# A change to a kernel

A Trainium2 kernel in raw Bass. Each change is traced through the code before it is run; then its result is given, and at the end why.

## The inputs

From the reference program:

~~~python
D_MODEL = 1024
BATCH = 1
SEQ = 256
DEPTH = 1
HEAD_DIM = 64
FOX_HEADS = 8
DIFF_HEADS = 4
FOX_WIDTH = FOX_HEADS * HEAD_DIM
DIFF_WIDTH = DIFF_HEADS * 2 * HEAD_DIM
MIX_WIDTH = FOX_WIDTH + DIFF_WIDTH
IN_WIDTH = 3 * FOX_WIDTH + FOX_HEADS + 3 * DIFF_WIDTH
D_FF = ((8 * D_MODEL // 3 + 255) // 256) * 256
BLOCK_Q = 128
EPS = 1e-6
PLE_DIM = 256
SGU_CHUNK = 128
SGU_GROUPS = 8
SGU_WIDTH = D_MODEL
SGU_GROUP_DIM = SGU_WIDTH // SGU_GROUPS
ATT_HEADS = 16
ATT_WIDTH = ATT_HEADS * HEAD_DIM
MOBA_BLOCK = 256
MOBA_TOPK = 3
Q_CHUNK = 64
REL_BUCKETS = 32
REL_MAX_DIST = 1024
D_FF_2 = 4 * D_MODEL
SPLITS = (SGU_WIDTH, SGU_WIDTH, ATT_WIDTH, ATT_WIDTH, ATT_WIDTH, D_MODEL, D_MODEL)
IN_COLS = sum(SPLITS)
_gather_blocks = jax.vmap(jax.vmap(lambda blocks, idx: blocks[idx]))
_drawn_inputs = setup_inputs
def setup_inputs(seed=0):
    out = dict(first_inputs(seed))
    for name, value in second_inputs(seed + 1).items():
        if name != "x":
            out[name + "_2"] = value
    return out
def setup_inputs(seed=0):
    import zlib
    import numpy as np
    out = dict(_drawn_inputs(seed))
    spreads = {}
    factors = {'ln1_g': 8.0,
     'ln2_g': 8.0,
     'b_f': 8.0,
     'fox_qk_g': 8.0,
     'diff_qk_g': 8.0,
     'diff_lam': 3.128,
     'diff_norm_g': 25.732,
     'ln_v_g_2': 41.912,
     'ln_v_b_2': 64.0,
     'norm_ple_g_2': 200.0,
     'norm_mix_g_2': 8.0,
     'b_sgu_spatial_2': 8.0,
     'rel_bias_2': 27.093,
     'norm_ffn_g_2': 8.0,
     'p_2': 8.0,
     'w_ple_gate_2': 8.0,
     'w_ple_proj_2': 8.0}
    for name, (base, spread) in spreads.items():
        noise = np.random.default_rng([zlib.crc32(name.encode()), seed]).standard_normal(out[name].shape)
        drawn = base * np.exp(spread * noise) if base else spread * noise
        out[name] = __import__('jax').numpy.asarray(drawn.astype(out[name].dtype))
    for name, factor in factors.items():
        out[name] = (out[name] * factor).astype(out[name].dtype)
    return out
~~~

## The kernel

This version passes the check below. Parts that the changes do not touch are left out, as marked.

~~~python
from contextlib import ExitStack
from math import exp as _exp
import numpy as np
import concourse.bass as bass
from concourse import mybir
F32 = mybir.dt.float32
F32R = mybir.dt.float32r
ALU = mybir.AluOpType
ACT = mybir.ActivationFunctionType
AX = mybir.AxisListType.X
P = 128
D = 1024
S = 256
TB = S // P
KC = D // P
HD = 64
FOX, DIFF, MOBA = 8, 4, 16
GATE = HD + FOX
W = 512
DFF = 2816
DFF2 = 4096
EPS = 1e-6
MASKED = -1e30
BUCKETS = 32
LAM_INIT = 0.8 - 0.6 * _exp(0.0)
SKEW = 384
RAW, SPL = 5, 3
C_ID, C_MASK, C_ALIBI, C_HOT = 0, 128, 384, 1408
C_ALL = C_HOT + SKEW
V_LN1, V_B1, V_LN2, V_MIX, V_FFN, V_PLE, V_BS, V_QK, V_DN = 0, 8, 24, 32, 40, 48, 56, 64, 68
V_ALL = 69
V_EARLY = V_LN2
V_C = V_ALL + 3
PAIRS = FOX // 2 + DIFF + MOBA // 2
FOX_P, DIFF_P = FOX // 2, DIFF
BETWEEN = {"fox": (2, 1, 2, 1, 2), 1: (2, 1, 2, 1, 1), 2: (3, 1, 1, 0, 1), 3: (2, 0, 2, 0, 1),
           "diff": (2, 0, 1, 0, 1), 7: (1, 0, 1, 0, 2),
           "moba": (2, 0, 1, 0, 1), 8: (2, 0, 1, 0, 0), 15: (2, 1, 1, 1, 1)}
def kind_of(u):
    return "fox" if u < FOX_P else "diff" if u < FOX_P + DIFF_P else "moba"
def plan():
    tiles, slabs, order = [], [], []
    def tile(name, n, chunks, operand, width=W):
        tiles.append(dict(name=name, n=n, K=chunks, operand=operand, width=width))
        return len(tiles) - 1
    def slab(T, weight, col, k0, chunks=4, width=W):
        s = len(slabs)
        slabs.append(dict(weight=weight, row=k0 * P, chunks=chunks, col=col, cols=width))
        return [("piece", dict(T=T, k=k0 + j, slab=s, off=j * width, first=j == 0, last=j == chunks - 1))
                for j in range(chunks)]
    def whole(name, n, weight, col, operand, width=W):
        T = tile(name, n, KC, operand, width)
        return slab(T, weight, col, 0, 4, width) + slab(T, weight, col, 4, 4, width) + [("evac", T)]
    def long(name, n, weight, operand, chunks):
        T = tile(name, n, chunks, operand)
        out = []
        for k0 in range(0, chunks, 4):
            out += slab(T, weight, n * W, k0, min(4, chunks - k0))
        return out + [("evac", T)]
    def halves(name, weight, col, operand, ahead, between, after=()):
        Ts = [tile(name, n, KC, operand) for n in range(2)]
        out = slab(Ts[0], weight, col, 0) + ahead + slab(Ts[1], weight, col + W, 0) + between
        for n, T in enumerate(Ts):
            out += slab(T, weight, col + n * W, 4) + [("evac", T)] + (after[n] if after else [])
        return out
    def insert(items, *at):
        out = list(items)
        for pos, steps in sorted(at, reverse=True, key=lambda x: x[0]):
            out[pos:pos] = steps
        return out
    def attention(us, filler, late=()):
        filler = list(filler)
        def fill(n):
            out = []
            while n > 0 and filler:
                it = filler.pop(0)
                out.append(it)
                n -= it[0] in ("piece", "ada")
            while filler and filler[0][0] not in ("piece", "ada"):
                out.append(filler.pop(0))
            return out
# ... lines 82 to 100 left out
    def turns(kind, n, pairs):
        return [("turn", (kind, n, h)) for h in pairs]
    def parts(kind, n, pairs):
        return [("part", (kind, n, h)) for h in pairs]
    ada = [("ada", j) for j in range(3 * KC)]
    fox = [tile("fox", n, KC, "h") for n in range(2)]
    def column(j):
        return [("col", j), ("part0", j)]
    def rows(j):
        return [("chunk", j), ("rows", j)]
# ... lines 111 to 113 left out
    for j in range(KC):
        slabs.append(dict(weight="w_in", row=j * P, chunks=1, col=0, cols=2 * W))
        pair = [("piece", dict(T=fox[n], k=j, slab=j, off=n * W, first=n == 0, last=n == 1)) for n in range(2)]
        if j < KC - 2:
# ... lines 118 to 133 left out
    tail += insert(fill, *[(j, [ada[10 + j]]) for j in range(8)])
    order += [("scores", 0), ("heads", 1), ("lam", 0)] + tail[:3]
    tail = tail[3:]
    order += attention(list(range(FOX_P + DIFF_P)), tail, ada[18:20] + [("grow", 0)])
    order += [("diffnorm", 0)] + ada[20:21] + turns("diff", 0, (0, 1)) + ada[21:22]
    order += slab(wo[0], "w_out", 0, 4) + [("evac", wo[0])]
    order += insert(slab(wo[1], "w_out", W, 4), (1, [("sums", (1, 0))])) + [("evac", wo[1]), ("sums", (1, 1))] + ada[22:24]
    order += [("mod", 2), ("norm", 1)]
    order += turns("norm", 1, (0, 1)) + parts("norm", 1, (0, 1)) + turns("norm", 1, (2, 3)) + parts("norm", 1, (2, 3))
    late = []
# ... lines 144 to 170 left out
    most = slab(wo[0], "w_out_2", 0, 0) + slab(wo[1], "w_out_2", W, 0)
    order += attention(list(range(FOX_P + DIFF_P, PAIRS)), gates, most[:3])
    order += [("merge", 1)] + most[3:6] + turns("merge", 1, (0, 1)) + most[6:]
    order += slab(wo[0], "w_out_2", 0, 4) + [("evac", wo[0])]
    order += insert(slab(wo[1], "w_out_2", W, 4), (2, [("sums", (3, 0)), *turns("norm", 3, (0, 1))]))
    order += [("evac", wo[1]), ("sums", (3, 1)), ("norm", 3)]
    order += halves("ff1", "w_ff1_2", 0, "h", turns("norm", 3, (2, 3)), [])
    turns2 = [turns("hid2", n, (0, 1)) for n in range(DFF2 // W)]
    for n in range(2, DFF2 // W):
        now = whole("ff1", n, "w_ff1_2", n * W, "h")
        order += insert(now, (4, turns2[n - 1] if n > 2 else turns2[0] + turns2[1]))
    order += insert(long("ff2", 0, "w_ff2_2", "hid", DFF2 // P), (4, turns2[-1]), (10, [("pT", 0)]))
    order += insert(long("ff2", 1, "w_ff2_2", "hid", DFF2 // P), (6, [("sums", (4, 0)), *turns("norm", 4, (0, 1))]))
    for n in (0, 1):
        order += long("ple_proj", n, "w_ple_proj_2", "p", 2) + [[("sums", (4, 1)), ("norm", 4)], []][n]
# ... lines 186 to 206 left out
TILES, SLABS, ORDER, TURNS = plan()
assert [p["slab"] for kind, p in ORDER if kind == "piece" and p["first"]] == list(range(len(SLABS)))
LAST_SLAB = {p["T"]: p["slab"] for kind, p in ORDER if kind == "piece"}
STREAM = [it for it in ORDER if it[0] in ("split", "ada", "chunk")]
STREAM_AT = {it: n for n, it in enumerate(STREAM)}
def transfers(it):
    return 2 if it[0] == "chunk" else 1
def spread(ap, n):
    return bass.AP(tensor=ap.tensor, offset=ap.offset, ap=[list(d) for d in ap.ap] + [[0, n]])
def backwards(ap):
    d = [list(x) for x in ap.ap]
    step, n = d[-1]
    return bass.AP(tensor=ap.tensor, offset=ap.offset + step * (n - 1), ap=d[:-1] + [[-step, n]])
def twice(ap):
    d = [list(d) for d in ap.ap]
    return bass.AP(tensor=ap.tensor, offset=ap.offset, ap=[d[0], [0, TB], d[1]])
def slabs_before(step, operand):
    n = 0
    for it in ORDER:
        if it == step:
            return n
        if it[0] == "piece" and it[1]["last"] and TILES[it[1]["T"]]["operand"] == operand:
            n = it[1]["slab"] + 1
    raise ValueError(step)
def turned_head(u, i):
    k = kind_of(u)
    if k == "fox":
        return 2 * u + i
    if k == "diff":
        return FOX + u - FOX_P
    return FOX + DIFF + 2 * (u - FOX_P - DIFF_P) + i
def pair_of_turned(j):
    if j < FOX:
        return j // 2
    if j < FOX + DIFF:
        return FOX_P + j - FOX
    return FOX_P + DIFF_P + (j - FOX - DIFF) // 2
def build(nc, A, out):
    ctx = ExitStack()
    with ctx:
        def sem(name):
            return ctx.enter_context(nc.semaphore(name))
        def sb(name, shape, dt=F32, where=None):
            return (where or ctx).enter_context(nc.sbuf_tensor(name, shape, dt))
        PS = ctx.enter_context(nc.psum_tensor("PS", [P, 8, W], F32))
        skew = nc.dram_tensor("skew_dram", [MOBA, SKEW], F32, kind="Internal")
        raw = sb("raw", [P, RAW, 4 * W])
        whi = sb("whi", [P, SPL, 4 * W], F32R)
        wlo = sb("wlo", [P, SPL, 4 * W], F32R)
        hT = sb("hT", [P, 2, KC, S], F32R)
        qT = sb("qT", [P, 2, 2, S], F32R)
        gk = ExitStack()
        kT = sb("kT", [P, 2, 2, S], F32R, gk)
        gk.close()
        pin = sb("pin", [P, TB, W])[:, :, 0:2 * P]
        x = sb("x", [P, TB, D])
        con = sb("con", [P, C_ALIBI])
        identr = sb("identr", [P, P], F32R)
        col = sb("col", [P, V_C + KC])
        cond32 = sb("cond32", [P, KC, 32])
        sel = sb("sel", [P, 1])
        lam = sb("lam", [P, 6])
        expo = sb("expo", [P, 16])
        mod = sb("mod", [P, 3, W])
        nmax = sb("nmax", [P, 2 * PAIRS, TB])
        lsum = sb("lsum", [P, 2 * PAIRS, TB])
        rinv = sb("rinv", [P, 2 * PAIRS, TB])
        nss = sb("nss", [P, 6, TB, 2])
        nrs = sb("nrs", [P, 6, TB])
        nrs2 = sb("nrs2", [P, 6, TB])
        ident = con[:, C_ID:C_ID + P]
        mask = con[:, C_MASK:C_MASK + 2 * P]
        g = ExitStack()
        tok1 = sb("tok1", [P, 6, TB, W], F32, g)
        sq = sb("sq", [P, TB, W], F32, g)
        gg = ExitStack()
        aff1 = sb("aff1", [P, 2, S], F32, gg)
        gg.close()
        mixT = sb("mixT", [P, 2, KC, S], F32R, g)
        alibi = sb("alibi", [P, DIFF, 2 * P], F32, g)
        AB = sb("AB", [P, 4, KC], F32, g)
        wfg = tok1[:, 5].rearrange("p t w -> p (t w)")[:, 0:KC * GATE].rearrange("p (k h) -> p k h", k=KC)
        wfgs = sb("wfgs", [P, 2, KC, GATE], F32R, g)
        bf = sb("bf", [GATE, 1], F32, g)
        fgt = sb("fgt", [GATE, 4, S], F32, g)
        ones = sb("ones", [GATE, S], F32, g)
        valT = sb("valT", [P, S], F32, g)
        cumq = sb("cumq", [P, TB, FOX], F32, g)
        ncum = sb("ncum", [P, 2, S], F32R, g)
        hss = sb("hss", [P, 4, TB * 8], F32, g)
        hrs = sb("hrs", [P, 4, TB * 8], F32, g)
        dss = sb("dss", [P, TB * DIFF], F32, g)
        drs = sb("drs", [P, TB * DIFF], F32, g)
        od = tok1[:, 1]
        g1row = tok1[:, 0].rearrange("p t w -> p (t w)")
        gg = ExitStack()
        vec = sb("vec", [V_ALL, P], F32, gg)
        crow = sb("crow", [KC, P], F32, gg)
        lamb = sb("lamb", [P, 4, HD], F32, gg)
        lprod = sb("lprod", [P, 2, HD], F32, gg)
        cond = sb("cond", [P, 2, KC], F32, gg)
        hot = sb("hot", [BUCKETS + 1, SKEW], F32, gg)
        table = sb("table", [BUCKETS + 1, MOBA], F32, gg)
        relrow = sb("relrow", [MOBA, SKEW], F32, gg)
        gg.close()
        gg = ExitStack()
        _ = sb("setup_space", [P, 1472], F32, gg)
        xn1 = sb("xn1", [P, TB, D], F32, gg)
        gg.close()
        gg = ExitStack()
        _ = sb("relrow_space", [P, 1024], F32, gg)
        sc1 = sb("sc1", [P, 2, 2, 3 * P], F32, gg)
        pt1 = sb("pt1", [P, 2, 3 * P], F32, gg)
        mcum = sb("mcum", [P, 2, 3 * P], F32, gg)
        gg.close()
        g.close()
        g = ExitStack()
        hidT1 = sb("hidT1", [P, 2, DFF // P, S], F32R, g)
        hid1 = sb("hid1", [P, 2, TB, W], F32, g)
        th1 = sb("th1", [P, TB, W], F32, g)
        xnb = sb("xnb", [P, TB, D], F32, g)
        affb = sb("affb", [P, 4, S], F32, g)
        g2row = sb("g2row", [P, D], F32, g)
        tmpb = affb[:, :, :].rearrange("p c s -> p (c s)").rearrange("p (t w) -> p t w", t=TB)
        g.close()
        g = ExitStack()
        tok2 = sb("tok2", [P, 3, TB, D], F32, g)
        ub = sb("ub", [P, TB, D], F32, g)
        vb = sb("vb", [P, TB, D], F32, g)
        toep = sb("toep", [P, MOBA, 2 * P], F32, g)
        sc2 = sb("sc2", [P, 2, 2, 3 * P], F32, g)
        pt2 = sb("pt2", [P, 2, 3 * P], F32, g)
        wsT = sb("wsT", [P, 8, P], F32, g)
        ws = sb("ws", [P, 8, P], F32, g)
        th2 = ws[:, :, :].rearrange("p g s -> p (g s)").rearrange("p (t w) -> p t w", t=TB)
        ybT = wsT[:, 0:2, :].rearrange("p g s -> p (g s)")
        bn = sb("bn", [P, TB, 2, 6], F32, g)
        mv = sb("mv", [P, TB, 2], F32, g)
        vrs = sb("vrs", [P, TB], F32, g)
        lngb = toep[:, 0:8, :].rearrange("p h k -> p (h k)").rearrange("p (a d) -> p a d", a=2)
        g.close()
        g = ExitStack()
        hid2 = sb("hid2", [P, 2, TB, W], F32, g)
        gg = ExitStack()
        hidT2 = sb("hidT2", [P, 2, DFF2 // P, S], F32R, gg)
        gg.close()
        pp = sb("pp", [P, TB, D], F32, g)
        gfin = sb("gfin", [P, D], F32, g)
        fin = sb("fin", [P, TB, D], F32, g)
        thp = sb("thp", [P, 2, TB, W], F32, g)
        pT = qT[:, :]
        g.close()
        raw_in = [sem(f"raw_in{i}") for i in range(RAW)]
        hi_made = sem("hi_made")
        lo_made = sem("lo_made")
        rows_done = sem("rows_done")
        ada_used = sem("ada_used")
        gemm_done = sem("gemm_done")
        cond_in = sem("cond_in")
        early_in = sem("early_in")
        early_ps = sem("early_ps")
        early_col = sem("early_col")
        first_done = sem("first_done")
        vec_in = sem("vec_in")
        x_in = sem("x_in")
        setup_in = sem("setup_in")
        late_bias_in = sem("late_bias_in")
        rows_ps = sem("rows_ps")
        row_in = sem("row_in")
        col_ps = sem("col_ps")
        sel_made = sem("sel_made")
        ab0_made = sem("ab0_made")
        aff_made = sem("aff_made")
        part_hi = sem("part_hi")
        part_lo = sem("part_lo")
        sums0_made = sem("sums0_made")
        gate_w_in = sem("gate_w_in")
        alibi_in = sem("alibi_in")
        c_ps = sem("c_ps")
        c_col = sem("c_col")
        vec_ps = sem("vec_ps")
        col_made = sem("col_made")
        cond_th = sem("cond_th")
        cond_made = sem("cond_made")
        zeroed = sem("zeroed")
        rel_ps = sem("rel_ps")
        rel_row = sem("rel_row")
        rel_out = sem("rel_out")
        rel_in = sem("rel_in")
        table_set = sem("table_set")
        lam_dot = sem("lam_dot")
        lam_exp = sem("lam_exp")
        lam_made = sem("lam_made")
        mod_in = sem("mod_in")
        mod_T = sem("mod_T")
        ab_made = sem("ab_made")
        g_ps = sem("g_ps")
# ... lines 404 to 487 left out
        def slab_view(t, slot, s):
            m = SLABS[s]
            return t[:, slot, 0:m["chunks"] * m["cols"]]
        def home(s):
            return (s // 2 % SPL, s % 2) if s < KC else ((s - KC // 2) % SPL, 0)
        def split_view(t, s):
            slot, half = home(s)
            return t[:, slot, half * 2 * W:half * 2 * W + SLABS[s]["chunks"] * SLABS[s]["cols"]]
        def slabs_under(s):
            slot, half = home(s)
            under = [e for e in range(s) if home(e)[0] == slot and (e >= KC or s >= KC or home(e)[1] == half)]
            return under[-1] + 1 if under else 0
        def landed(eng, it):
            n = STREAM_AT[it]
            eng.wait_ge(raw_in[n % RAW], 16 * sum(transfers(STREAM[m]) for m in range(n % RAW, n + 1, RAW)))
            return n % RAW
        def bank0(T):
            return 2 * (T % 2)
        def tile_ps(T):
            return PS[:, bank0(T):bank0(T) + TB, 0:TILES[T]["width"]]
        def complete(eng, T):
            if T == 0:
                eng.wait_ge(first_done, 1)
            else:
                eng.wait_ge(gemm_done, LAST_SLAB[T] + 1)
        def by_rows(T):
            return TILES[T]["name"] in ("w_out", "ple") and TILES[T]["n"] == 1
        def rows_complete(eng, T, t):
            if by_rows(T) and t == 0:
                eng.wait_ge(rows_done, 1 if TILES[T]["name"] == "w_out" else 2)
            else:
                complete(eng, T)
# ... lines 520 to 533 left out
        def turn_bank(q):
            return 4 + (q % 4 if q >= 2 else q % 2)
        def chunk_bank(j):
            return 6 + j % 2
        def row_of(j):
            return mod[:, 0, j % 2 * 256:(j % 2 + 1) * 256]
        def turn_of(key):
            kind, n, h = key
# ... lines 542 to 546 left out
            if kind == "diff":
                return od[:, :, c], ((od_made, 1),), mixT, 4 + 2 * h
            if kind == "merge":
                return tok2[:, 0, :, n * W + h * 2 * P:n * W + (h + 1) * 2 * P], ((merged, n + 1),), hT, 4 * n + 2 * h
            if kind == "hid":
                return hid1[:, n % 2, :, c], ((hid_in, n + 1),), hidT1, 4 * n + 2 * h
            return hid2[:, n % 2, :, c], ((hid2_in, n + 1),), hidT2, 4 * n + 2 * h
        def is_affine(key):
            return key[0] == "norm" and key[1] == 1
        def affine(key):
            h = 2 * (key[2] % 2)
            return affb[:, h:h + 2, :]
        def gain_of(key, c):
            kind, n, h = key
            if kind == "norm" and n >= 2:
                v = (V_MIX, V_FFN, V_PLE)[n - 2] + 2 * h + c
                return col[:, v:v + 1]
            if kind == "diff":
                return col[:, V_ALL + 2:V_ALL + 3]
            return 0.5 if kind == "merge" else None
        def heads_of(u):
            k = kind_of(u)
            if k == "moba":
                c = (u - FOX_P - DIFF_P) * P
                return tok2[:, 0, :, c:c + P], tok2[:, 1, :, c:c + P], 0.125, 1.0, (tok2_in, 4)
            j = 0 if k == "fox" else 3
            c = (u if k == "fox" else u - FOX_P) * P
            gq, gk = (V_ALL, V_QK + 1) if k == "fox" else (V_ALL + 1, V_QK + 3)
            return (tok1[:, j, :, c:c + P], tok1[:, j + 1, :, c:c + P],
                    col[:, gq:gq + 1], col[:, gk:gk + 1], (qk_ready, 2 if k == "fox" else 4))
        def scores_sb(u):
            return (sc2 if kind_of(u) == "moba" else sc1)[:, u % 2]
        def probs_T(u):
            return pt2 if kind_of(u) == "moba" else pt1
        def heads_bank(u):
            return 7 if kind_of(u) == "moba" else 4
        def probs_bank(u, n):
            return (4, 6)[n] if kind_of(u) == "moba" else 6
        def grow_bank(i):
            return (5, 6)[i]
        def squares_of(n, t, h):
            if n in (3, 4):
                return mod[:, t, :]
            return (None, xnb, xnb, None, None, fin)[n][:, t, h * W:(h + 1) * W]
        NSETUP = 6
        NROWS = 10
        QB = ((0, P), (P, 3 * P))
        block = ctx.enter_context(nc.Block())
        @block.sync
        def _(sp):
            sp.dma_start(crow[:, :], A["c"].rearrange("a (r q) -> (a r) q", q=P)).then_inc(cond_in, 16)
            sp.dma_start(con[:, C_ID:C_ID + P], A["constants"][:, C_ID:C_ID + P]).then_inc(cond_in, 16)
            for n, it in enumerate(STREAM):
                if it == ("chunk", 0):
# ... lines 601 to 611 left out
                elif it == ("split", 2):
                    for r in (0, HD):
                        sp.dma_start(wfg[:, :, r:r + FOX], A["w_in"][0, :, 3 * W:3 * W + FOX].rearrange("(c p) h -> p c h", p=P)
                                     ).then_inc(gate_w_in, 16)
                if n >= RAW:
                    kind, i = STREAM[n - RAW]
                    if kind == "ada":
                        sp.wait_ge(ada_used, i - KC + 1)
# ... lines 620 to 623 left out
                if it[0] == "chunk":
                    dst = raw[:, n % RAW, :].rearrange("p (k a c) -> p k a c", k=KC, a=2)
                    for a in range(2):
                        c = a * D + it[1] * P
                        sp.dma_start(dst[:, :, a, :], A["w_ada"][0, :, c:c + P].rearrange("(k p) c -> p k c", p=P)
                                     ).then_inc(raw_in[n % RAW], 16)
                    continue
                if it[0] == "ada":
                    pack, k = divmod(it[1], KC)
                    w, dst = A["w_ada"], raw[:, n % RAW, :]
                    src = w[0, k * P:(k + 1) * P, pack * 4 * W:(pack + 1) * 4 * W]
                else:
                    m = SLABS[it[1]]
                    src = A[m["weight"]][0, m["row"]:m["row"] + m["chunks"] * P,
                                         m["col"]:m["col"] + m["cols"]].rearrange("(c p) n -> p c n", p=P)
                    dst = slab_view(raw, n % RAW, it[1]).rearrange("p (c n) -> p c n", c=m["chunks"])
                sp.dma_start(dst, src).then_inc(raw_in[n % RAW], 16)
            for n in range(2 * TB):
                t, h = divmod(n, 2)
# ... lines 643 to 647 left out
        def _(pe):
            reader = {}
            def take(*banks):
                for b in banks:
                    for s, v in reader.pop(b, ()):
                        pe.wait_ge(s, v)
            def products(out_ap, pairs):
                for n, (a, b) in enumerate(pairs):
                    last = pe.matmul(out_ap, a, b, start=(n == 0), stop=(n == len(pairs) - 1))
                return last
# ... lines 658 to 677 left out
            def operand(T, k, t):
                name = TILES[T]["operand"]
                big = hidT1 if TILES[T]["K"] == DFF // P else hidT2
                src = {"h": hT, "mix": mixT, "p": pT, "hid": big}[name]
                return src[:, 0, k, t * P:(t + 1) * P], src[:, 1, k, t * P:(t + 1) * P]
            for it in ORDER:
# ... lines 684 to 694 left out
                    def product(k, off, t):
                        wh = split_view(whi, s)[:, off:off + width]
                        wl = split_view(wlo, s)[:, off:off + width]
                        ah, al = operand(T, k, t)
                        o = PS[:, bank0(T) + t, 0:width]
                        end = k == TILES[T]["K"] - 1
                        pe.matmul(o, ah, wh, start=(k == 0), stop=False)
                        pe.matmul(o, ah, wl, start=False, stop=False)
                        return pe.matmul(o, al, wh, start=False, stop=end)
# ... lines 704 to 721 left out
                elif kind == "cond":
                    pe.wait_ge(cond_in, 32)
                    pe.transpose(PS[:, 5, 0:KC], crow[:, :], ident[0:KC, 0:KC]).then_inc(c_ps, 1)
                    reader[5] = [(c_col, 1)]
                elif kind == "early":
                    pe.wait_ge(early_in, 32)
                    take(5)
                    pe.transpose(PS[:, 5, 0:V_EARLY], vec[0:V_EARLY, :], ident[0:V_EARLY, 0:V_EARLY]).then_inc(early_ps, 1)
                    reader[5] = [(early_col, 1)]
                elif kind == "rows":
# ... lines 732 to 736 left out
                    for k in range(KC):
                        r = 32 * (k % 4)
                        last = pe.matmul(PS[r:r + 32, b, 0:256], cond32[:, k, :], raw[:, slot, k * 256:(k + 1) * 256],
                                         start=k < 4, stop=k >= 4)
                    last.then_inc(rows_ps, 1)
                    reader[b] = [(row_in, i + 1)]
                elif kind == "xT":
# ... lines 744 to 747 left out
                    for t in range(TB):
                        pe.transpose(PS[:, b, t * P:(t + 1) * P], xn1[:, t, i * P:(i + 1) * P], ident)
                    reader[b] = [(aff_made, i + 1)]
                elif kind == "col":
                    pe.wait_ge(row_in, i + 1)
                    if i == 0:
                        pe.wait_ge(sel_made, 1)
                    for a in range(2):
                        last = pe.matmul(PS[:, chunk_bank(i), S + a:S + a + 1], row_of(i)[:, a * P:(a + 1) * P], sel[:, :],
                                         start=True, stop=True)
                    last.then_inc(col_ps, 1)
                elif kind == "vectors":
                    pe.wait_ge(vec_in, 16 * NROWS)
                    take(5)
                    pe.transpose(PS[:, 5, 0:V_ALL], vec[:, :], ident[0:V_ALL, 0:V_ALL]).then_inc(vec_ps, 1)
                    reader[5] = [(col_made, 1)]
                elif kind == "relbias":
# ... lines 765 to 769 left out
                elif kind == "ada":
# ... lines 771 to 774 left out
                    for j in range(4):
                        last = pe.matmul(PS[32 * j:32 * j + 32, 7, :], cond32[:, k, :],
                                         raw[:, slot, j * W:(j + 1) * W], start=(k == 0), stop=(k == KC - 1))
                    if k == KC - 1:
                        reader[7] = [(mod_in, pack)]
                    last.then_inc(ada_used, 1)
                elif kind == "mod":
                    for n, pk in enumerate((1, 2)):
                        pe.wait_ge(mod_in, pk)
                        take(4 + n)
                        for c in range(4):
                            last = pe.transpose(PS[:, 4 + n, c * P:(c + 1) * P], mod[:, pk, c * P:(c + 1) * P], ident)
                    last.then_inc(mod_T, 1)
                    reader[4] = reader[5] = [(ab_made, 1)]
                elif kind == "grow":
# ... lines 790 to 792 left out
                    for j in range(2):
                        r = 32 * (2 * i + j)
                        last = pe.matmul(PS[:, b + j, :], ident[:, r:r + 1].to_broadcast([P, P]), mod[:, 1 + i, :],
                                         start=True, stop=True)
                    last.then_inc(g_ps, 1)
                    reader[b] = reader[b + 1] = [((g1_row, g2_row)[i], 1)]
                elif kind == "turn":
# ... lines 800 to 805 left out
                    for c in range(2):
                        for t in range(TB):
                            o = c * S + t * P
                            last = pe.transpose(PS[:, b, o:o + P], src[:, t, c * P:(c + 1) * P], ident)
                    last.then_inc(turned, 1)
                    reader[b] = [(turn_lo, q + 1)]
# ... lines 812 to 822 left out
                elif kind == "cum":
                    take(5)
                    pe.wait_ge(cum_made, 1)
                    for t in range(TB):
                        last = pe.transpose(PS[:, 5, t * FOX:(t + 1) * FOX], fgt[0:FOX, 3, t * P:(t + 1) * P],
                                            ident[0:FOX, 0:FOX])
                    last.then_inc(cumq_ps, 1)
                    reader[5] = [(cumq_in, 1)]
                elif kind == "heads":
# ... lines 832 to 835 left out
                    for n, src in enumerate((q, k)):
                        for t in range(TB):
                            last = pe.transpose(PS[:, b, n * S + t * P:n * S + (t + 1) * P], src[:, t, :], ident)
                    last.then_inc(heads_ps, 1)
                    reader[b] = [(heads_lo, i + 1)]
                elif kind == "scores":
# ... lines 842 to 848 left out
                    for t, (c0, c1) in enumerate(QB):
                        picks = kind_of(u) == "fox"
                        for m, (qp, kp) in enumerate(((0, 0), (0, 1), (1, 0))):
                            for n, r in enumerate(rows):
                                last = pe.matmul(PS[:, 5 + n, c0:c1], qT[r, slot, qp, t * P:(t + 1) * P],
                                                 kT[r, slot, kp, 0:c1 - c0], start=m == 0, stop=m == 2 and not picks)
                                if (t, m) == (1, 2) and not picks:
                                    last.then_inc(score_ps, 1)
                        for part in range(2 * picks):
                            for n, r in enumerate(rows):
                                pick = identr[r, n * HD + 2 * u + n:n * HD + 2 * u + n + 1].to_broadcast([HD, P])
                                last = pe.matmul(PS[:, 5 + n, c0:c1], pick, ncum[r, part, 0:c1 - c0], start=False,
                                                 stop=part == 1)
# ... lines 862 to 865 left out
                elif kind == "probsT":
# ... lines 867 to 877 left out
                    for m, c in enumerate((0, P, 2 * P)):
                        last = pe.transpose(PS[:, probs_bank(u, n), m * P:(m + 1) * P], src[:, n, c:c + P], ident)
                    last.then_inc(probs_ps, 1)
                    reader[probs_bank(u, n)] = [(probs_sb, j + 1)]
# ... lines 882 to 911 left out
                elif kind == "back":
# ... lines 913 to 915 left out
                    for t in range(TB):
                        last = pe.transpose(PS[:, 4, t * P:(t + 1) * P], ybT[:, t * P:(t + 1) * P], ident)
                    last.then_inc(back_ps, 1)
                    reader[4] = [(yb_in, m + 1)]
                elif kind == "spatial":
                    pe.wait_ge(ws_low, 1)
                    take(4, 5)
                    for gr in range(8):
                        last = pe.transpose(PS[:, 4 + gr // 4, (gr % 4) * P:(gr % 4 + 1) * P], ws[:, gr, :], ident)
                    last.then_inc(ws_ps, 1)
                    reader[4] = reader[5] = [(ws_T, 1)]
# ... lines 927 to 937 left out
                elif kind == "pT":
                    pe.wait_ge(p_in, 16)
                    take(4)
                    for c in range(2):
                        for t in range(TB):
                            last = pe.transpose(PS[:, 4, c * S + t * P:c * S + (t + 1) * P],
                                                pin[:, t, c * P:(c + 1) * P], ident)
                    last.then_inc(p_ps, 1)
                    reader[4] = [(p_lo, 1)]
        @block.scalar
        def _(act):
# ... lines 949 to 952 left out
            def squares(n, h):
                if n == 1:
                    act.wait_ge(rel_out, 16)
                if n in (3, 4):
                    act.wait_ge(sums_made, 4 * (n - 1) + 2 * h)
                for t in range(TB):
                    act.wait_ge(x_done, 2 * (2 * n - 2 + h) + t + 1)
                    act.activation(squares_of(n, t, h), x[:, t, h * W:(h + 1) * W], ACT.Square,
                                   accum_out=nss[:, n, t, h:h + 1]).then_inc(sums_made, 1)
            for it in ORDER:
                kind, i = it
                if kind == "split":
                    slot = landed(act, it)
                    if slabs_under(i):
                        act.wait_ge(gemm_done, slabs_under(i))
                    act.activation(split_view(whi, i), slab_view(raw, slot, i), ACT.Copy).then_inc(hi_made, 1)
                elif kind == "sums0":
                    act.wait_ge(x_in, 16)
                    act.activation(xn1[:, 0, :], x[:, 0, :], ACT.Square, accum_out=nss[:, 0, 0, 0:1]).then_inc(sums0_made, 1)
                elif kind == "rows":
                    act.wait_ge(rows_ps, i + 1)
# ... lines 974 to 979 left out
                elif kind == "cond":
                    act.wait_ge(c_col, 1)
                    act.activation(cond[:, 0, :], col[:, V_C:V_C + KC], ACT.Tanh, scale=0.5).then_inc(cond_th, 1)
                elif kind == "setup":
                    act.wait_ge(zeroed, 1)
                    act.wait_ge(gate_w_in, 32)
                    act.activation(wfgs[:, 0], wfg[:, :, :], ACT.Copy).then_inc(wfg_hi, 1)
                elif kind == "lam":
                    act.wait_ge(lam_dot, 1)
                    act.activation(lam[:, 2:4], lam[:, 0:2], ACT.Exp).then_inc(lam_exp, 1)
                elif kind == "grow":
                    act.wait_ge(g_ps, i + 1)
# ... lines 992 to 996 left out
                elif kind == "norm" and i < 2:
                    act.wait_ge(norm_rs, i + 1)
                    act.activation((xn1, xnb)[i][:, 0, :], x[:, 0, :], ACT.Copy, scale=nrs[:, i, 0:1]).then_inc(xn_act, 1)
                elif kind == "part" or kind == "turn" and not is_affine(i):
                    q = TURNS[i]
# ... lines 1002 to 1030 left out
                elif kind == "heads":
                    u, slot = i, i % 2
                    _, _, gq, gk, _ = heads_of(u)
                    act.wait_ge(heads_ps, u + 1)
                    if u >= 2:
                        act.wait_ge(score_ps, 2 * (u - 1))
                    act.activation(qT[:, slot, 0, :], PS[:, heads_bank(u), 0:S], ACT.Copy, scale=gq)
                    act.activation(kT[:, slot, 0, :], PS[:, heads_bank(u), S:2 * S], ACT.Copy, scale=gk).then_inc(heads_hi, 1)
                elif kind == "scores":
                    sc = scores_sb(i)
                    for n in range(2):
                        a = 2 * i + n
                        for t, (c0, c1) in enumerate(QB):
                            act.wait_ge(smax, 2 * a + t + 1)
                            act.activation(sc[:, n, c0:c1], sc[:, n, c0:c1], ACT.Exp, bias=nmax[:, a, t:t + 1],
                                           scale=-1.0, accum_out=lsum[:, a, t:t + 1]).then_inc(exp_done, 1)
                elif kind == "probsT":
                    u, n = i
# ... lines 1049 to 1053 left out
                elif kind == "values":
                    u, kd = i, kind_of(i)
                    act.wait_ge(value_ps, u + 1)
                    if kd == "fox":
# ... lines 1058 to 1060 left out
                        act.wait_ge(value_in, u + 1)
                        act.activation(mixT[:, 0, u, :], valT[:, :], ACT.Copy).then_inc(mix_hi, 1)
                    elif kd == "moba":
                        m = u - FOX_P - DIFF_P
# ... lines 1065 to 1084 left out
                elif kind == "evac":
                    T = i
                    name, n, width = TILES[T]["name"], TILES[T]["n"], TILES[T]["width"]
                    ps, cols = tile_ps(T), slice(n * W, (n + 1) * W)
                    rs, half_rs = nrs, nrs2
                    def rows(out, func, factor, n):
                        act.wait_ge(norm_rs, n + 1)
                        for t in range(TB):
                            last = act.activation(out[:, t, :], PS[:, bank0(T) + t, :], func, scale=factor[:, n, t:t + 1])
                        return last
# ... lines 1095 to 1140 left out
        def _(dve):
            own = [0]
            def then(ins):
                ins.then_inc(dve_step, 1)
                own[0] += 1
                dve.wait_ge(dve_step, own[0])
            def whole(t):
                return t.bitcast(F32)
            dve.memset(table[BUCKETS:BUCKETS + 1, :], MASKED).then_inc(table_set, 1)
            for it in ORDER:
                kind, i = it
                if kind == "split":
                    slot = landed(dve, it)
                    dve.wait_ge(hi_made, i + 1)
                    if slabs_under(i):
                        dve.wait_ge(gemm_done, slabs_under(i))
                    dve.tensor_tensor(split_view(wlo, i), slab_view(raw, slot, i),
                                      whole(split_view(whi, i)), ALU.subtract).then_inc(lo_made, 1)
                elif kind == "cond":
                    dve.wait_ge(c_ps, 1)
                    dve.tensor_copy(col[:, V_C:V_C + KC], PS[:, 5, 0:KC]).then_inc(c_col, 1)
                    dve.tensor_reduce(sel[:, :], ident[:, 0:P:32], AX, ALU.add).then_inc(sel_made, 1)
                    dve.wait_ge(c_col, 1)
                    dve.wait_ge(cond_th, 1)
                    then(dve.scalar_tensor_tensor(out=cond[:, 1, :], in0=cond[:, 0, :], scalar=1.0,
                                                  in1=col[:, V_C:V_C + KC], op0=ALU.add, op1=ALU.mult))
                    dve.tensor_scalar(cond32[:, :, :], spread(cond[:, 1, :], 32), 0.5, None, ALU.mult
                                      ).then_inc(cond_made, 1)
                elif kind == "early":
                    dve.wait_ge(early_ps, 1)
                    dve.tensor_copy(col[:, 0:V_EARLY], PS[:, 5, 0:V_EARLY]).then_inc(early_col, 1)
                    dve.wait_ge(early_col, 1)
                    dve.tensor_scalar(col[:, V_B1 + KC:V_LN2], col[:, V_B1 + KC:V_LN2], 1.0, None, ALU.add
                                      ).then_inc(ab0_made, 1)
                elif kind == "sums0":
                    dve.wait_ge(x_in, 16)
                    dve.tensor_tensor_reduce(xn1[:, 1, :], x[:, 1, :], x[:, 1, :], 1.0, 0.0, ALU.mult, ALU.add,
                                             nss[:, 0, 1, 0:1]).then_inc(sums0_made, 1)
                elif kind == "col":
                    b = chunk_bank(i)
                    dve.wait_ge(col_ps, i + 1)
                    dve.wait_ge(ab0_made, 1 + i)
                    dve.tensor_scalar(AB[:, 1, i:i + 1], PS[:, b, S:S + 1], col[:, V_B1 + i:V_B1 + i + 1], None, ALU.add)
                    dve.scalar_tensor_tensor(out=AB[:, 0, i:i + 1], in0=PS[:, b, S + 1:S + 2],
                                             scalar=col[:, V_B1 + KC + i:V_B1 + KC + i + 1],
                                             in1=col[:, V_LN1 + i:V_LN1 + i + 1], op0=ALU.add, op1=ALU.mult
                                             ).then_inc(ab0_made, 1)
                    dve.wait_ge(ab0_made, 2 + i)
# ... lines 1189 to 1195 left out
                elif kind == "vectors":
                    dve.wait_ge(vec_ps, 1)
                    then(dve.tensor_copy(col[:, V_LN2:V_ALL], PS[:, 5, V_LN2:V_ALL]))
                    dve.tensor_scalar(col[:, V_ALL:V_ALL + 1], col[:, V_QK:V_QK + 1], HD ** -0.5, None, ALU.mult)
                    dve.tensor_scalar(col[:, V_ALL + 1:V_ALL + 2], col[:, V_QK + 2:V_QK + 3], HD ** -0.5, None, ALU.mult)
                    dve.tensor_scalar(col[:, V_ALL + 2:V_ALL + 3], col[:, V_DN:V_DN + 1], 1.0 - LAM_INIT, None,
                                      ALU.mult).then_inc(col_made, 1)
                elif kind == "setup":
                    dve.wait_ge(cond_in, 32)
                    dve.tensor_copy(identr[:, :], ident)
                    dve.memset(ones[:, :], 1.0)
                    dve.wait_ge(gate_w_in, 32)
                    dve.wait_ge(wfg_hi, 1)
                    dve.tensor_tensor(wfgs[:, 1], wfg[:, :, :], whole(wfgs[:, 0]), ALU.subtract).then_inc(wfg_lo, 1)
                elif kind == "lam":
                    dve.wait_ge(setup_in, 16 * NSETUP)
                    for n in range(2):
                        last = dve.tensor_tensor_reduce(lprod[:, n, :], lamb[:, 2 * n, :], lamb[:, 2 * n + 1, :],
                                                        1.0, 0.0, ALU.mult, ALU.add, lam[:, n:n + 1])
                    last.then_inc(lam_dot, 1)
                    dve.wait_ge(lam_exp, 1)
                    dve.scalar_tensor_tensor(out=lam[:, 4:5], in0=lam[:, 2:3], scalar=LAM_INIT, in1=lam[:, 3:4],
                                             op0=ALU.add, op1=ALU.subtract).then_inc(lam_made, 1)
                elif kind == "relbias":
                    dve.wait_ge(rel_ps, 1)
                    dve.tensor_copy(relrow[:, :], PS[0:MOBA, 4, 0:SKEW]).then_inc(rel_row, 1)
                elif kind == "ada" and i % KC == KC - 1:
                    pack = i // KC
                    dve.wait_ge(ada_used, i - KC + 1)
                    dve.wait_ge(late_bias_in, 16 * 4)
                    dve.tensor_tensor(mod[:, pack, :], PS[:, 7, :], mod[:, pack, :], ALU.add).then_inc(mod_in, 1)
                elif kind == "mod":
                    dve.wait_ge(mod_T, 1)
                    def columns(b, j0):
                        return PS[:, b, :].rearrange("p (c j r) -> p j c r", c=4, j=4)[:, j0:j0 + 2, :, 0]
                    dve.tensor_copy(AB[:, 3, :].rearrange("p (j c) -> p j c", j=2), columns(4, 2))
                    dve.scalar_tensor_tensor(out=AB[:, 2, :].rearrange("p (j c) -> p j c", j=2), in0=columns(5, 0),
                                             scalar=1.0,
                                             in1=col[:, V_LN2:V_LN2 + KC].rearrange("p (j c) -> p j c", j=2),
                                             op0=ALU.add, op1=ALU.mult).then_inc(ab_made, 1)
                elif kind == "norm" and i < 2:
# ... lines 1237 to 1322 left out
                elif kind == "scores":
# ... lines 1324 to 1326 left out
                    for n in range(2):
# ... lines 1328 to 1350 left out
                        for t, (c0, c1) in enumerate(QB):
# ... lines 1352 to 1354 left out
                            dve.tensor_tensor_reduce(made, score, bias[t], -1.0, 3e38,
                                                     ALU.add, ALU.min, nmax[:, a, t:t + 1]).then_inc(smax, 1)
                    for n in range(2):
                        a = 2 * u + n
# ... lines 1359 to 1436 left out
                elif kind == "evac":
                    T = i
# ... lines 1439 to 1498 left out
        def _(pool):
            own = [0]
            def then(ins):
                ins.then_inc(pool_step, 1)
                own[0] += 1
                pool.wait_ge(pool_step, own[0])
            def inverse_root(dst, sums, width):
                then(pool.tensor_scalar(dst, sums, 1.0 / width, EPS, ALU.mult, ALU.add))
                n = dst.shape[-1]
                return pool.tensor_tensor(dst, dst, expo[:, 0:n], ALU.pow)
# ... lines 1509 to 1514 left out
            for it in ORDER:
# ... lines 1516 to 1525 left out
                elif kind == "final":
                    for t in range(TB):
                        c = slice(t, t + 1)
                        pool.wait_ge(sums_made, 4 * 4 + 2 + t + 1)
                        then(pool.tensor_tensor(nss[:, 5, c, 0], nss[:, 5, c, 0], nss[:, 5, c, 1], ALU.add))
                        inverse_root(nrs[:, 5, c], nss[:, 5, c, 0], D).then_inc(norm_rs, 1)
                elif kind == "norm":
                    n = i
# ... lines 1534 to 1546 left out
                    if n == 0:
# ... lines 1548 to 1551 left out
                        for r in (0, HD):
                            pool.dma_start(bf[r:r + FOX, :], A["b_f"].rearrange("a h -> h a")).then_inc(setup_in, 16)
                        pool.dma_start(con[:, C_MASK:C_ALIBI], A["constants"][:, C_MASK:C_ALIBI]).then_inc(setup_in, 16)
                    elif n == 2:
                        pool.wait_ge(gemm_done, slabs_before(("norm", 2), "hid"))
# ... lines 1557 to 1561 left out
                    elif n == 3:
                        pool.wait_ge(score_ps, 2 * PAIRS)
                        pool.dma_start(pin[:, :, :], A["p_2"][0, 0].rearrange("(t p) f -> p t f", p=P)).then_inc(p_in, 16)
                    elif n == 4:
                        pool.wait_ge(gemm_done, slabs_before(("norm", 4), "hid"))
# ... lines 1567 to 1578 left out
                elif kind == "layernorm":
                    pool.wait_ge(mv_made, 1)
                    then(pool.tensor_scalar(vrs[:, :], mv[:, :, 1], 1.0, EPS, ALU.mult, ALU.add))
                    pool.tensor_tensor(vrs[:, :], vrs[:, :], expo[:, 0:TB], ALU.pow).then_inc(vrs_made, 1)
                    pool.wait_ge(ln_in, 32)
                    for t in range(TB):
# ... lines 1585 to 1591 left out
def q_affine(key):
    return key[2]
# ... lines 1594 to 1609 left out
_INS = ["x", "c", "ln1_g", "ln2_g", "w_ada", "b_ada", "w_in", "b_f", "fox_qk_g", "diff_qk_g", "diff_lam",
# ... lines 1611 to 1613 left out
def kernel(**inputs):
# ... lines 1615 to 1618 left out
    for name in _INS + ["constants"]:
        a = constants() if name == "constants" else np.ascontiguousarray(inputs[name])
        arrays[f"in_{name}"] = a
        args[name] = nc.dram_tensor(f"in_{name}", a.shape, mybir.dt.from_np(a.dtype), kind="ExternalInput").ap()
    result = nc.dram_tensor("out_x", (1, S, D), F32, kind="ExternalOutput").ap()
# ... lines 1624 to 1627 left out
~~~

## The check

Each version is built for the chip and then run in the instruction-level simulator with its race detector on. The run must end, and the outputs must be finite and agree with the reference within bounds. A version can fail by a data race, a semaphore race, a deadlock, NaN or inf, wrong values, a read of memory that it has not written, or a refusal by the build. The simulator fills memory that was never written with NaN and refuses most reads of bytes that still belong to an earlier tile.

## Change 1, to the kernel above

~~~diff
--- before.py
+++ after.py
@@ -25,6 +25,7 @@
 LAM_INIT = 0.8 - 0.6 * _exp(0.0)
 SKEW = 384
 RAW, SPL = 5, 3
+STAGE = 19848
 C_ID, C_MASK, C_ALIBI, C_HOT = 0, 128, 384, 1408
 C_ALL = C_HOT + SKEW
 V_LN1, V_B1, V_LN2, V_MIX, V_FFN, V_PLE, V_BS, V_QK, V_DN = 0, 8, 24, 32, 40, 48, 56, 64, 68
@@ -250,39 +251,16 @@
             return (where or ctx).enter_context(nc.sbuf_tensor(name, shape, dt))
         PS = ctx.enter_context(nc.psum_tensor("PS", [P, 8, W], F32))
         skew = nc.dram_tensor("skew_dram", [MOBA, SKEW], F32, kind="Internal")
-        raw = sb("raw", [P, RAW, 4 * W])
         whi = sb("whi", [P, SPL, 4 * W], F32R)
         wlo = sb("wlo", [P, SPL, 4 * W], F32R)
         hT = sb("hT", [P, 2, KC, S], F32R)
-        qT = sb("qT", [P, 2, 2, S], F32R)
-        gk = ExitStack()
-        kT = sb("kT", [P, 2, 2, S], F32R, gk)
-        gk.close()
-        pin = sb("pin", [P, TB, W])[:, :, 0:2 * P]
-        x = sb("x", [P, TB, D])
-        con = sb("con", [P, C_ALIBI])
-        identr = sb("identr", [P, P], F32R)
-        col = sb("col", [P, V_C + KC])
-        cond32 = sb("cond32", [P, KC, 32])
-        sel = sb("sel", [P, 1])
-        lam = sb("lam", [P, 6])
-        expo = sb("expo", [P, 16])
-        mod = sb("mod", [P, 3, W])
-        nmax = sb("nmax", [P, 2 * PAIRS, TB])
-        lsum = sb("lsum", [P, 2 * PAIRS, TB])
-        rinv = sb("rinv", [P, 2 * PAIRS, TB])
-        nss = sb("nss", [P, 6, TB, 2])
-        nrs = sb("nrs", [P, 6, TB])
-        nrs2 = sb("nrs2", [P, 6, TB])
-        ident = con[:, C_ID:C_ID + P]
-        mask = con[:, C_MASK:C_MASK + 2 * P]
         g = ExitStack()
+        mixT = sb("mixT", [P, 2, KC, S], F32R, g)
         tok1 = sb("tok1", [P, 6, TB, W], F32, g)
         sq = sb("sq", [P, TB, W], F32, g)
         gg = ExitStack()
         aff1 = sb("aff1", [P, 2, S], F32, gg)
         gg.close()
-        mixT = sb("mixT", [P, 2, KC, S], F32R, g)
         alibi = sb("alibi", [P, DIFF, 2 * P], F32, g)
         AB = sb("AB", [P, 4, KC], F32, g)
         wfg = tok1[:, 5].rearrange("p t w -> p (t w)")[:, 0:KC * GATE].rearrange("p (k h) -> p k h", k=KC)
@@ -346,16 +324,40 @@
         lngb = toep[:, 0:8, :].rearrange("p h k -> p (h k)").rearrange("p (a d) -> p a d", a=2)
         g.close()
         g = ExitStack()
+        hidT2 = sb("hidT2", [P, 2, DFF2 // P, S], F32R, g)
         hid2 = sb("hid2", [P, 2, TB, W], F32, g)
-        gg = ExitStack()
-        hidT2 = sb("hidT2", [P, 2, DFF2 // P, S], F32R, gg)
-        gg.close()
+        g.close()
+        g = ExitStack()
         pp = sb("pp", [P, TB, D], F32, g)
         gfin = sb("gfin", [P, D], F32, g)
         fin = sb("fin", [P, TB, D], F32, g)
         thp = sb("thp", [P, 2, TB, W], F32, g)
+        g.close()
+        _ = sb("stage_space", [P, STAGE])
+        qT = sb("qT", [P, 2, 2, S], F32R)
+        gk = ExitStack()
+        kT = sb("kT", [P, 2, 2, S], F32R, gk)
+        gk.close()
+        pin = sb("pin", [P, TB, W])[:, :, 0:2 * P]
+        x = sb("x", [P, TB, D])
+        con = sb("con", [P, C_ALIBI])
+        identr = sb("identr", [P, P], F32R)
+        col = sb("col", [P, V_C + KC])
+        cond32 = sb("cond32", [P, KC, 32])
+        sel = sb("sel", [P, 1])
+        lam = sb("lam", [P, 6])
+        expo = sb("expo", [P, 16])
+        mod = sb("mod", [P, 3, W])
+        nmax = sb("nmax", [P, 2 * PAIRS, TB])
+        lsum = sb("lsum", [P, 2 * PAIRS, TB])
+        rinv = sb("rinv", [P, 2 * PAIRS, TB])
+        nss = sb("nss", [P, 6, TB, 2])
+        nrs = sb("nrs", [P, 6, TB])
+        nrs2 = sb("nrs2", [P, 6, TB])
+        ident = con[:, C_ID:C_ID + P]
+        mask = con[:, C_MASK:C_MASK + 2 * P]
         pT = qT[:, :]
-        g.close()
+        raw = sb("raw", [P, RAW, 4 * W])
         raw_in = [sem(f"raw_in{i}") for i in range(RAW)]
         hi_made = sem("hi_made")
         lo_made = sem("lo_made")
~~~

### Trace

1. Hunks in order.
 - A constant `STAGE = 19848` appears.
 - `raw`, `qT`, `kT`/`pin`, `x`, `con` through `nrs2` leave the front of SBUF. `whi`, `wlo`, `hT` stay there.
 - `mixT` moves in front of `tok1`, so what follows the closed `aff1` is now `alibi`.
 - `hidT2` moves in front of `hid2`. Both close before `pp`, `gfin`, `fin`, `thp`.
 - `stage_space` is allocated over the phase region, then the small tensors, then `raw`. No PSUM bank, semaphore, shape or instruction changes.

2. Does the phase region fit under `stage_space`? STAGE is 19848*4 = 79392 B.
 - Layer 1: mixT 16384, tok1 24576, sq 4096, alibi 4096, AB 128, wfgs 4608, bf 4, fgt 4096, ones 1024, valT 1024, cumq 64, ncum 2048, hss and hrs 512, dss and drs 64: 62724. The attention tail adds 4096+6144+3072+3072 = 16384, giving 79108. The xn1 branch gives 62724+5888+8192 = 76804.
 - FFN 1: 45056+8192+4096+8192+4096+4096 = 73728.
 - Layer 2: 24576+8192+8192+16384+6144+3072+4096+4096+96+16+8 = 74872.
 - Layer 2 FFN: 65536+8192 = 73728. The tail group is 28672.
 The largest, 79108, stays 284 B under the reserve, so no persistent tensor is overlaid.

3. Does the total fit? Front: 24576+24576+16384 = 65536. With the stage: 144928. Small tensors: qT 4096, pin 4096, x 8192, con 1536, identr 512, col 320, cond32 1024, sel 4, lam 24, expo 64, mod 6144, three of 256, nss 96, nrs 48, nrs2 48 = 26972, giving 171900. raw 40960 gives 212860. The Trainium skill's SBUF page gives 224 KiB less 16 KiB of scratch, 212992. That leaves 132 B. If each tensor were padded to 32 B, sel, lam, nrs and nrs2 would add 28+8+16+16 = 68, for 212928. It still fits by 64 B; the allocator's exact padding is not printed.

4. `kT` closes just before `pin` in both versions, so `pin` still overlays `kT` exactly. The load keeps `pool.wait_ge(score_ps, 2 * PAIRS)`. `pT = qT[:, :]` is still bound after `qT` exists.

5. Layer 1 against FFN 1. `hidT1` covers offsets 0..45056. Before, these were tok1, sq, mixT; now mixT, tok1, sq, the same set. `alibi` starts at 45056 in both, so hid1, xnb, affb, g2row keep their neighbours. Is `g1row` (now 16384..20480) overwritten early? It serves the w_out evacuation, and the x sums, norm 1 and the FFN products precede the first hid turn. Those products follow the evacuation, so the new offset is harmless.

6. Layer 2 against its FFN. `hid2` moves from 0..8192 to 65536..73728, over the end of `pt2`, all of `wsT` and most of `ws`. Who last reads those? Probability products, `ybT` transposes, and th2 around the gates. The first hid2 write waits `complete(eng, T)` for ff1, whose PE work follows in queue order the value products and the merge turns, which wait on `merged`. PE matmuls complete in program order by the skill. That orders the old uses ahead of the new writes. The exact th2 reader is left out.

7. `hidT2` moves to 0..65536 over tok2, ub, vb, toep, sc2 and part of pt2. Its first turn is later still, after an ff1 evacuation. `pp`, at hidT2+0, was also at hidT2+0 before (both followed the 8192 B of hid2). gfin, fin and thp keep their places over it as well. The pool wait on `slabs_before(("norm", 4), "hid")` therefore protects the same bytes.

8. `aff1` is 2048 B at 28672 before, over the start of `mixT`; its late writers came after value products. Now it is 45056..47104, heads 0 and 1 of `alibi`. Can the alibi DMA overlap the affine results of chunks 0..7? aff1's readers are the part0 steps, through the last `("part0", 7)`. The alibi transfer has its own `alibi_in`, and the issue site is in omitted lines. If issued with the early setup loads it would race with `aff_made` writes. If issued behind the chunk stream, the queue's ring waits may order it. The printed `norm 0` loads use `setup_in`, with NSETUP 6, and not `alibi_in`. Nothing printed closes this or proves it, so it stays open.

9. Moving `raw` last leaves its slots, `landed` counts and views alone. No operand becomes illegal: all tensors still start on partition 0 and on 4-byte boundaries.

10. Weighing: space closes by a thin but positive margin, and every visible overlay keeps an ordering line. The riskiest new access is the alibi load over aff1. Its separate semaphore hints at a later, deferred load, and no printed line establishes its order. The second risk, hid2 over ws, is closed by `eng.wait_ge(gemm_done, LAST_SLAB[T] + 1)`. The forecast is a pass with real doubt; a failure would most likely be a data race between the alibi load and aff1.

Verdict before the run: it passes the check (chance of passing: 64 in 100).

### Result

The version was refused by the build.

~~~text
AssertionError: ran out of SBUF while allocating tensor raw (dt.float32[128, 5, 2048]); need 40960B, have 40880B (base=188464, top=229344)
  line 1626, in kernel: build(nc, args, result)
  line 360, in build: raw = sb("raw", [P, RAW, 4 * W])
  line 251, in sb: return (where or ctx).enter_context(nc.sbuf_tensor(name, shape, dt))
~~~

## Trying a fix

The build stops at `raw = sb("raw", [P, RAW, 4 * W])`: 5 * 2048 * 4 = 40960 B are needed, and 229344 - 188464 = 40880 B are left, so the layout is 80 B too large. `top` lies 32 B below 224 KiB. With 16384 B of scratch the counted tensors end at 16384 + 171900 = 188284, so the base also holds 180 B of rounding or reserve not counted exactly. The new line `STAGE = 19848` reserves 79392 B, while the longest phase branch, through `mcum`, counts 79108 B: 284 B are spare there. A repair has to release at least 80 B without putting phase tensors under `qT`. Trimming this spare does so without shrinking a tensor in use; 19808 words are 79232 B, which also holds the branch if `bf`, `dss` and `drs` are rounded to 64 B each.

~~~diff
--- before.py
+++ after.py
@@ -26,5 +26,5 @@
 SKEW = 384
 RAW, SPL = 5, 3
-STAGE = 19848
+STAGE = 19808
 C_ID, C_MASK, C_ALIBI, C_HOT = 0, 128, 384, 1408
 C_ALL = C_HOT + SKEW
~~~

The reserve shrinks by 160 B, twice the shortage, so `raw` should fit with about 80 B left. The longest branch still ends at 79108 B, or 79232 B with rounding to 64 B, hence not over `qT`. The build stopped before any run, so a hidden fault may now show: `aff1` lies over `alibi`, whose load is in left-out lines, and `hid2` lies over `ws`. The first of these carries most of the doubt. Chance of passing: 72 in 100.

The patched version passed the check.

The pass confirms that the smaller reserve builds, and no race was reported with `aff1` over `alibi` or `hid2` over `ws`; it was not run on a chip. The patch cures the fault and keeps the new layout. It gives up 160 B of spare reserve, leaving 124 B above the counted 79108 B. How the unlisted 180 B is made up stays unproven.

## Why change 1 failed

The deciding rule is that a fixed reserve costs its full size, whatever the phase groups inside it use. The printed allocation lines show it, and the range in the refusal gives the shortage. Before the change no reserve stood: the persistent tensors (133468 B) and the longest group (79108 B) summed to 212576 B. The change brought 212860 B, where the same overhead allows at most 212780 B.

On a chip. The build refuses this version, so no program exists and nothing reaches a chip.

The trace in hindsight. Step 3 went wrong. It reached 212860 B and closed with "It still fits by 64 B; the allocator's exact padding is not printed." It took the skill's SBUF figure, which that page writes as ≈208 KiB, as an exact 212992 B limit, and assumed no overhead beyond 68 B of padding. Together those assumptions were wrong by at least 64 + 80 = 144 B. Step 10 repeated the error with "space closes by a thin but positive margin".

Step 2 had already found 284 B of unused reserve and treated it only as safety. The printed code shows that the old layout did not pay those bytes, so its pass proved only a printed sum of 212576 B to fit. The new sum lay above anything a pass had shown.

Step 8 left a possible race between the `alibi` load and `aff1` open, and step 10 ranked it as the likeliest failure. The patched version keeps that overlay, since only `STAGE` differs, and its run reported no race.

To carry over. When a layout change replaces phase groups with a fixed reserve, compare the new byte total with the total that passed. Growth that ends within a few hundred bytes of the approximate 208 KiB limit is not settled by such a count, because small allocator overheads decide it: 212860 B was refused, while the patched 212700 B was built, although it too is above 212576 B.
